# A change to a kernel

A Trainium2 kernel in Tile. Each change is traced through the code before it is run; then its result is given, and at the end why.

## The inputs

From the reference program:

~~~python
D_MODEL = 2048
BATCH = 1
SEQ = 256
DEPTH = 1
CHUNK = 64
Q_BLOCK = 128
N_MEM = 256
EPS = 1e-6
D_FF = 5504
MLA_HEADS = 8
QK_NOPE = 128
QK_ROPE = 64
V_HEAD = 128
Q_LORA = 512
KV_LORA = 256
ROPE_THETA = 10000.0
RWKV_HEADS = 16
RWKV_HEAD = 64
RWKV_WIDTH = RWKV_HEADS * RWKV_HEAD
DECAY_LORA = 64
A_LORA = 64
GATE_LORA = 128
LNX_EPS = 64e-5
MEM_HEADS = 4
MEM_HEAD = 256
N_BRANCH = 2
MLA_COLS = Q_LORA + KV_LORA + QK_ROPE
RWKV_COLS = 3 * RWKV_WIDTH + DECAY_LORA + A_LORA + GATE_LORA
GATE_COLS = N_BRANCH * D_MODEL
IN_COLS = MLA_COLS + RWKV_COLS + GATE_COLS
kernel_name = 'hybrid_mla_rwkv7_gated_macaron_layer'
~~~

The reference program's inputs, by name, type and shape:

~~~text
x: float32 [1, 256, 2048]
mem: float32 [1, 256, 2048]
positions: int32 [1, 256]
n_ffn1_pre: float32 [1, 2048]
n_ffn1_post: float32 [1, 2048]
w_ffn1_gate: float32 [1, 2048, 5504]
w_ffn1_up: float32 [1, 2048, 5504]
w_ffn1_down: float32 [1, 5504, 2048]
n_mix_pre: float32 [1, 2048]
n_mix_post: float32 [1, 2048]
w_in: float32 [1, 2048, 8256]
b_gate: float32 [1, 4096]
n_q_lat: float32 [1, 512]
w_uq: float32 [1, 512, 1536]
n_kv_lat: float32 [1, 256]
w_ukv: float32 [1, 256, 2048]
w_oa: float32 [1, 1024, 2048]
mu_shift: float32 [1, 3328]
w0: float32 [1, 1024]
w_w2: float32 [1, 64, 1024]
a0: float32 [1, 1024]
w_a2: float32 [1, 64, 1024]
w_g2: float32 [1, 128, 1024]
k_k: float32 [1, 1024]
k_a: float32 [1, 1024]
r_k: float32 [1, 16, 64]
lnx_w: float32 [1, 1024]
lnx_b: float32 [1, 1024]
w_ob: float32 [1, 1024, 2048]
w_o: float32 [1, 2048, 2048]
n_x_pre: float32 [1, 2048]
n_x_post: float32 [1, 2048]
n_mem: float32 [1, 2048]
w_cq: float32 [1, 2048, 1024]
w_ckv: float32 [1, 2048, 2048]
w_co: float32 [1, 1024, 2048]
n_ffn2_pre: float32 [1, 2048]
n_ffn2_post: float32 [1, 2048]
w_ffn2_gate: float32 [1, 2048, 5504]
w_ffn2_up: float32 [1, 2048, 5504]
w_ffn2_down: float32 [1, 5504, 2048]
~~~

## The kernel

This version passes the check below. Parts that the changes do not touch are left out, as marked.

~~~python
import math
from contextlib import ExitStack, contextmanager
import numpy as np
import concourse.bass as bass
import concourse.tile as tile
from concourse import mybir
from concourse.masks import make_identity
from concourse._compat import with_exitstack
F32 = mybir.dt.float32
F32R = mybir.dt.float32r
I32 = mybir.dt.int32
AF = mybir.ActivationFunctionType
ALU = mybir.AluOpType
AX = mybir.AxisListType
PSUM = bass.MemoryType.PSUM
P = 128
D = 2048
T = 256
NT = T // P
KD = D // P
DFF = 5504
KF = DFF // P
EPS = 1e-6
# ... lines 24 to 44 left out
NC = T // CHUNK
GP = 4
HEADS_G = 2 * GP
PAIRS = 2 * GP
LNX_EPS = 64e-5
# ... lines 50 to 65 left out
class Layer:
    def __init__(self, ctx, tc, a):
# ... lines 68 to 75 left out
        self.stat = mk("stat", 4)
# ... lines 77 to 79 left out
        self.psm = mk("psm", 4, space=PSUM)
# ... lines 81 to 88 left out
        self.mhalf = self.const.tile([P, 1], F32, tag="mhalf", name="mhalf")
        nc.gpsimd.memset(self.mhalf, -0.5)
        self.pad(self.const, 128)
        warm = self.const.tile([P, 1], F32, tag="warm", name="warm")
        nc.scalar.activation(out=warm, in_=self.mhalf, func=AF.Copy, scale=self.mhalf)
# ... lines 94 to 99 left out
        self.X = self.hpool.tile([P, NT, D], F32, tag="big", name="X")
# ... lines 101 to 105 left out
    def c(self, name, rows=P):
        o = 0
        for n, w in CST.items():
            if n == name:
                return self.cst[:rows, o : o + w]
            o += w
    @contextmanager
    def priority(self, base):
        keep = self.tc.cur_priority
        self.tc.cur_priority = base
        yield
        self.tc.cur_priority = keep
    @contextmanager
    def hot(self):
        keep = self.tc.cur_priority
        self.tc.cur_priority = self.hot_next
        yield
        self.hot_next = self.tc.cur_priority
        self.tc.cur_priority = keep
    @contextmanager
    def ahead(self, n):
        self.tc.cur_priority -= n
        yield
        self.tc.cur_priority += n
    def weave(self, hot, first, fill, second):
        at = {0: first, 1: second}
        def run(i, g):
            with self.priority(at[i]):
                v = next(g, None)
                at[i] = self.tc.cur_priority
            return v
        with self.tc.manual_schedule(engines={mybir.EngineType.PE}):
            owed = 0.0
            while (want := run(0, hot)) is not None:
                while (not want()) if callable(want) else owed < want:
# ... lines 141 to 147 left out
    def after(self, ins, prev):
        same = ins.ins.engine == prev.ins.engine
        kind = mybir.DependencyClass.NoSync if same else mybir.DependencyClass.Sync
        self.tc.add_manual_dep(
            ins.ins, prev.ins.name, mybir.DependencyInfo(kind, mybir.DependencyReason.DATA), reason="order")
    def weights(self, w, nk, c0, n, feed=None, still=False):
        nc = self.nc
        kt = WT // n
        for k in range(0, nk, kt):
# ... lines 157 to 164 left out
            for j in range(0, m, step):
# ... lines 166 to 169 left out
                with self.ahead(self.lead):
                    cast = nc.scalar.copy(out=hi[:, e], in_=raw[:, e])
                    self.last_split = nc.vector.tensor_sub(
                        out=lo[:, e], in0=raw[:, e], in1=hi[:, e].bitcast(F32))
                if self.hold:
                    for ins, prev in zip((cast, self.last_split), self.hold.pop(0)):
                        if prev is not None:
                            self.after(ins, prev)
                for i in range(j, j + step):
                    yield k + i, hi[:, i * n : (i + 1) * n], lo[:, i * n : (i + 1) * n]
# ... lines 180 to 182 left out
    def lin_ch_steps(self, w, nk, c0, n, x, evac, feed=None):
        nc = self.nc
        nt = n // P
        ps = [self.psm.tile([P, 2, T], F32, tag="mm", name="mm") for _ in range(nt)]
        for k, hi, lo in self.weights(w, nk, c0, n, feed, True):
# ... lines 188 to 195 left out
            yield k
# ... lines 197 to 201 left out
    def lin_tok(self, *args):
        for _ in self.lin_tok_steps(*args):
            pass
    def lin_tok_steps(self, w, nk, c0, n, xh, xl, evac, skew=0):
        nc = self.nc
        ps = [self.psm.tile([P, n], F32, tag="mm", name="mm") for _ in range(NT)]
        def part(x, t, k):
            return x[t][:, k, :] if isinstance(x, list) else x[:, k, t * P : (t + 1) * P]
        def step(t, k, hi, lo):
            nc.tensor.matmul(ps[t], part(xh, t, k), hi, start=(k == 0), stop=False)
            nc.tensor.matmul(ps[t], part(xh, t, k), lo, start=False, stop=False)
            self.last_mm = nc.tensor.matmul(ps[t], part(xl, t, k), hi, start=False, stop=(k == nk - 1))
        held = []
        for k, hi, lo in self.weights(w, nk, c0, n):
            if k >= nk - skew:
                held.append((k, hi, lo))
                continue
            for t in range(NT):
                step(t, k, hi, lo)
                yield k
        for t in range(NT):
            for h in held:
                step(t, *h)
            if skew:
                evac(t, ps[t])
        if not skew:
            for t in range(NT):
                evac(t, ps[t])
    def rstd(self, ss, n, half=False):
# ... lines 231 to 233 left out
        tot = self.stat.tile([P, 1], F32, tag="tot", name="tot")
        r = self.stat.tile([P, 1], F32, tag="rstd", name="rstd", bufs=8)
        add = f * EPS
        if m > 1:
            nc.vector.tensor_reduce(out=tot, in_=ss[:, : m - 1], axis=AX.X, op=ALU.add)
            nc.vector.tensor_scalar(out=tot, in0=tot, scalar1=f / n, scalar2=add, op0=ALU.mult, op1=ALU.add)
            add = tot
        nc.vector.tensor_scalar(
            out=r, in0=ss[:, m - 1 : m], scalar1=f / n, scalar2=add, op0=ALU.mult, op1=ALU.add)
        nc.gpsimd.tensor_tensor(out=r, in0=r, in1=self.mhalf, op=ALU.pow)
        return r
    def row(self, r):
        nc = self.nc
        ps = self.pss.tile([P, T], F32, tag="sm", name="rB")
        for t in range(NT):
            nc.tensor.matmul(
                ps[:, t * P : (t + 1) * P], r[t].broadcast_to([P, P]), self.ident, start=True, stop=True)
        out = self.stat.tile([P, T], F32, tag="row", name="row", bufs=2)
        nc.scalar.copy(out=out, in_=ps)
        return out
    def lazy_row(self, r):
        made = []
        def get():
            if not made:
                made.append(self.row(r() if callable(r) else r))
            return made[0]
        return get
    def sumsq(self, src, acc):
        n = src.shape[-1]
        junk = self.tmp.tile([P, 512], F32, tag="junk", name="junk")
        return self.nc.scalar.activation(out=junk[:, :n], in_=src, func=AF.Square, accum_out=acc)
    def split(self, src, hi, lo, g=None):
# ... lines 266 to 268 left out
        return (
            nc.scalar.activation(out=hi, in_=src, func=AF.Copy, scale=g),
            nc.vector.scalar_tensor_tensor(
                out=lo, in0=src, scalar=g, in1=hi.bitcast(F32), op0=ALU.mult, op1=ALU.subtract))
    def transposed(self, src, hi, lo, gain, t, k0):
        nc = self.nc
        m = src.shape[-1] // P
        pt = self.pst.tile([P, m, P], F32, tag="tr", name="tr")
        for j in range(m):
            nc.tensor.transpose(pt[:, j, :], src[:, j * P : (j + 1) * P], self.ident)
        s = slice(t * P, (t + 1) * P)
        if isinstance(hi, list):
            self.split(pt, hi[t][:, k0 : k0 + m, :], lo[t][:, k0 : k0 + m, :])
            return
        if gain is None:
            self.split(pt, hi[:, k0 : k0 + m, s], lo[:, k0 : k0 + m, s])
            return
        for j in range(m):
            self.split(pt[:, j, :], hi[:, k0 + j, s], lo[:, k0 + j, s], self.col(gain, k0 + j))
    def pre_norm(self, gain, update, spill=None, hold=False):
        nc = self.nc
        h = self.hpool.tile([P, KD, 2, T], F32R, tag="hT", name="hT", bufs=1)
        hi, lo = h[:, :, 0, :], h[:, :, 1, :]
        ss = [self.stat.tile([P, 4], F32, tag="ss", name="ss") for _ in range(NT)]
        done = []
        for c in range(4):
            s = slice(c * 512, (c + 1) * 512)
            pts = [self.pst.tile([P, 2, T], F32, tag="tr", name="tr") for _ in range(2)]
            for t in range(NT):
                new = update(t, s)
                if hold and c + t > 2:
                    self.after(new, done[c + t - 3][1])
                for j in range(4):
                    nc.tensor.transpose(
                        pts[j // 2][:, j % 2, t * P : (t + 1) * P],
                        self.X[:, t, (c * 4 + j) * P : (c * 4 + j + 1) * P], self.ident)
                if spill is not None:
                    nc.sync.dma_start(out=spill[t * P : (t + 1) * P, s], in_=self.X[:, t, s])
# ... lines 307 to 309 left out
            done.append(last)
            for t in range(NT):
                square = self.sumsq(self.X[:, t, s], ss[t][:, c : c + 1])
                if hold:
                    self.after(square, last[0])
# ... lines 315 to 318 left out
    def pre_norm_input(self, srcT, gain, pool):
        nc = self.nc
        h = pool.tile([P, KD, 2, T], F32R, tag="hT", name="hT", bufs=1)
# ... lines 322 to 329 left out
    def input_stats(self, blocks):
        made = []
        def r():
            if not made:
                ss = [self.stat.tile([P, 4], F32, tag="ss", name="ss") for _ in range(NT)]
# ... lines 335 to 340 left out
    def post_norm(self, lin, post, half):
        nc = self.nc
        y = self.hpool.tile([P, NT, D], F32, tag="big", name="y")
        ss = [self.stat.tile([P, 4], F32, tag="ss", name="ss") for _ in range(NT)]
        before = self.last_split
        r = {}
        for c in range(4):
            g = self.gp.tile([P, 512], F32, tag="g", name="g")
            s = slice(c * 512, (c + 1) * 512)
            self.after(nc.sync.dma_start(out=g, in_=post[:, s].partition_broadcast(P)), before)
# ... lines 351 to 356 left out
        def update(t, s, shared=False):
            x = self.X[:, t, s]
            if shared:
                nc.scalar.activation(out=y[:, t, s], in_=y[:, t, s], func=AF.Copy, scale=r[t])
                nc.gpsimd.tensor_add(out=x, in0=x, in1=y[:, t, s])
                return
            return nc.vector.scalar_tensor_tensor(
                out=x, in0=y[:, t, s], scalar=r[t], in1=x, op0=ALU.mult, op1=ALU.add)
        return update
    def ffn(self, normed, wg, wu, wd, post):
        nc = self.nc
        h, _, row, *feed = normed
        with self.tc.tile_pool(name="hid", bufs=1) as hid:
            mh = hid.tile([P, KF, T], F32R, tag="mh", name="mh")
            ml = hid.tile([P, KF, T], F32R, tag="ml", name="ml")
            for c0 in range(0, DFF, 256):
                n = min(256, DFF - c0)
                gate = {}
                def ev_gate(j, ps):
                    sg = hid.tile([P, T], F32, tag="sg", name="sg", bufs=2)
                    nc.vector.tensor_mul(sg, ps, row())
                    nc.scalar.activation(out=sg, in_=sg, func=AF.Silu)
                    nc.vector.tensor_mul(sg, sg, row())
                    gate[j] = sg
# ... lines 381 to 384 left out
                if c0 == 0:
                    both = (self.lin_ch_steps(wg, KD, c0, n, h, ev_gate, *feed),
                            self.lin_ch_steps(wu, KD, c0, n, h, ev_up))
                    for k in range(0, KD + 4, 4):
# ... lines 389 to 392 left out
                self.lin_ch(wg, KD, c0, n, h, ev_gate)
                self.lin_ch(wu, KD, c0, n, h, ev_up)
            return self.post_norm(
                lambda c, ev: self.lin_tok(wd, KF, c * 512, 512, mh, ml, ev, SKEW * (c == 3)), post, True)
    def rope_tables(self, tp):
# ... lines 398 to 407 left out
        for out, turn, shift in ((self.sin, 0.0, 0.0), (self.cos, 0.25, math.pi / 2)):
            k = tp.tile([P, NT, 32], F32, tag="rok", name="rok", bufs=2)
            r = tp.tile([P, NT, 32], F32, tag="ror", name="ror", bufs=2)
            nc.vector.tensor_scalar(
                out=k, in0=ang, scalar1=1.0 / (2.0 * math.pi), scalar2=turn, op0=ALU.mult, op1=ALU.add)
            nc.vector.tensor_scalar(
                out=k, in0=k, scalar1=ROUND_MAGIC, scalar2=ROUND_MAGIC, op0=ALU.add, op1=ALU.subtract)
            src = ang
            for part in TWO_PI_PARTS:
                nc.vector.scalar_tensor_tensor(
                    out=r, in0=k, scalar=-part, in1=src, op0=ALU.mult, op1=ALU.add)
                src = r
            nc.vector.tensor_scalar(
                out=r, in0=r, scalar1=shift, scalar2=3.1415925, op0=ALU.add, op1=ALU.min)
            nc.vector.tensor_scalar_max(r, r, -3.1415925)
            nc.scalar.activation(out=out, in_=r, func=AF.Sin)
    def rope(self, pool, x1, x2, o1, o2, t):
# ... lines 425 to 427 left out
        bc = lambda tb: tb[:, t, :].unsqueeze(1).broadcast_to(shape)
        cos, sin = bc(self.cos), bc(self.sin)
# ... lines 430 to 437 left out
    def latent_norm(self, pool, ps, r, n, hi, lo, gain, t):
        nc = self.nc
        ss = self.stat.tile([P, 1], F32, tag="ss1", name="ss1")
        self.sumsq(ps, ss)
        nc.vector.tensor_scalar(out=ss, in0=ss, scalar1=r[t], scalar2=r[t], op0=ALU.mult, op1=ALU.mult)
# ... lines 443 to 445 left out
        nc.scalar.activation(out=cn[:, :n], in_=ps, func=AF.Copy, scale=q)
        self.transposed(cn[:, :n], hi, lo, gain, t, 0)
    def softmax(self, pool, sc, scale):
        nc = self.nc
        n = sc.shape[-1]
        mx = self.stat.tile([P, 1], F32, tag="mx", name="mx")
        sm = self.stat.tile([P, 1], F32, tag="sm", name="sm")
        nc.vector.tensor_reduce(out=mx, in_=sc, axis=AX.X, op=ALU.max)
        nc.vector.tensor_scalar_mul(mx, mx, -scale)
        p = pool.tile([P, 256], F32, tag="p", name="p", bufs=3)
        nc.scalar.activation(out=p[:, :n], in_=sc, func=AF.Exp, bias=mx, scale=scale, accum_out=sm)
# ... lines 457 to 459 left out
    def mla_latents(self, mp, pool, normed):
        nc, w_in = self.nc, self.a["w_in"]
        h, r, _ = normed
# ... lines 463 to 469 left out
        self.lin_tok(w_in, KD, 0, 512, h[:, :, 0], h[:, :, 1],
                     lambda t, ps: self.latent_norm(mp, ps, r, 512, self.cqh, self.cql, "n_q_lat", t))
        def ev(t, ps):
            self.latent_norm(mp, ps[:, :256], r, 256, self.ckh, self.ckl, "n_kv_lat", t)
            kr = pool.tile([P, 2, 2, 32], F32, tag="kr", name="kr", bufs=2)
            x1, x2 = ps[:, 256:288].unsqueeze(1), ps[:, 288:320].unsqueeze(1)
# ... lines 476 to 483 left out
        self.lin_tok(w_in, KD, 512, 320, h[:, :, 0], h[:, :, 1], ev)
    def mla_heads(self, pool):
# ... lines 486 to 490 left out
        for c in range(4):
            psk = [self.psm.tile([P, T], F32, tag="mm", name="mm") for _ in range(2)]
            psv = [self.psm.tile([P, T], F32, tag="mm", name="mm") for _ in range(2)]
# ... lines 494 to 499 left out
                    s = slice(j * 256, j * 256 + P)
                    nc.tensor.matmul(psk[j], hi[:, s], kh[:, k, :], start=first, stop=False)
                    nc.tensor.matmul(psk[j], hi[:, s], kl[:, k, :], start=False, stop=False)
                    nc.tensor.matmul(psk[j], lo[:, s], kh[:, k, :], start=False, stop=last)
                for t in range(NT):
                    s = slice(t * P, (t + 1) * P)
                    nc.tensor.matmul(psv[t], kh[:, k, s], hv, start=first, stop=False)
                    nc.tensor.matmul(psv[t], kh[:, k, s], lv, start=False, stop=False)
                    nc.tensor.matmul(psv[t], kl[:, k, s], hv, start=False, stop=last)
# ... lines 509 to 514 stand in the diff
                qn = pool.tile([P, 2, P], F32, tag="qn", name="qn", bufs=2)
                qr = pool.tile([P, 2, 64], F32, tag="qr", name="qr", bufs=2)
                nc.scalar.copy(out=qn, in_=v[:, :, :128])
                self.rope(pool, v[:, :, 128:160], v[:, :, 160:192], qr[:, :, :32], qr[:, :, 32:], t)
                pt = self.pst.tile([P, 3, P], F32, tag="tr", name="tr")
                for j in range(2):
                    nc.tensor.transpose(pt[:, j, :], qn[:, j, :], self.ident)
                nc.tensor.transpose(pt[:, 2, :], qr.rearrange("p a b -> p (a b)"), self.ident)
                s = slice(t * P, (t + 1) * P)
                nc.scalar.copy(out=self.qnT[:, 2 * c : 2 * c + 2, s], in_=pt[:, :2, :])
                nc.vector.tensor_copy(out=self.qrT[:, c, s], in_=pt[:, 2, :])
            self.lin_tok(a["w_uq"], 4, c * 384, 384, self.cqh, self.cql, ev)
    def mla_attend(self, pool):
# ... lines 528 to 532 left out
        scale = 192.0 ** -0.5
        for h in range(8):
            pt = self.pst.tile([P, 3, P], F32, tag="tr", name="tr")
            for qb in range(NT):
# ... lines 537 to 543 left out
                p = self.softmax(pool, sc[:, :n], scale)
# ... lines 545 to 553 left out
    def rw_columns(self, pool):
# ... lines 555 to 562 left out
        ):
            so, n = COLS[src]
            nc.vector.tensor_scalar(
                out=self.k2[:, o : o + n], in0=self.cols[:, so : so + n],
                scalar1=m, scalar2=b, op0=ALU.mult, op1=ALU.add)
# ... lines 568 to 572 left out
    def shifted(self, pool, out, ps, row, mu, omu):
# ... lines 574 to 576 left out
        nc.scalar.activation(out=out, in_=x, func=AF.Copy, scale=omu)
        nc.vector.scalar_tensor_tensor(
            out=out[:, 1:], in0=x[:, : T - 1], scalar=mu, in1=out[:, 1:], op0=ALU.mult, op1=ALU.add)
# ... lines 580 to 583 left out
    def rw_proj_rk_steps(self, pool, normed, g):
        h, _, row = normed
        w_in = self.a["w_in"]
        r = pool.tile([P, GP, T], F32, tag="r", name="r")
        k = pool.tile([P, GP, T], F32, tag="k", name="k")
        for dst, base, nm in ((k, 1856, "k"), (r, 832, "r")):
            for sl in range(2):
                def ev(j, ps):
                    p = 2 * sl + j
                    self.shifted(pool, dst[:, p, :], ps, row, self.col("mu_" + nm, g * GP + p), self.col2("omu_" + nm, g * GP + p))
                for _ in self.lin_ch_steps(w_in, KD, base + g * 512 + sl * 256, 256, h, ev):
                    yield 2 * CH_US
        self.rk = r, k
    def rw_proj_lora(self, pool, normed):
        h, _, row = normed
        nc = self.nc
        self.twa = pool.tile([P, T], F32, name="twa")
        self.sg = pool.tile([P, T], F32, name="sg")
        def ev(j, ps):
            dst, nm = self.sg, ("wa", "g")[j]
            self.shifted(pool, dst, ps, row, self.col("mu_" + nm, 0), self.col2("omu_" + nm, 0))
            if j == 0:
                nc.scalar.activation(out=self.twa[:64], in_=dst[:64], func=AF.Tanh)
                nc.scalar.copy(out=self.twa[64:], in_=dst[64:])
            else:
# ... lines 609 to 617 stand in the diff
        nc.gpsimd.memset(z, 0.0)
        for c in range(2):
            nc.gpsimd.dma_start(out=self.vraw[0:1, c * 512 : (c + 1) * 512], in_=z)
        for c in range(2):
            s = slice(c * 512, (c + 1) * 512)
            mu = self.gp.tile([P, 512], F32, tag="g", name="g")
            nc.sync.dma_start(out=mu, in_=self.a["mu_v"][:, s].partition_broadcast(P))
            def ev(t, ps):
                cur = mp.tile([P, 512], F32, tag="hn", name="vc", bufs=2)
                prev = pool.tile([P, 512], F32, tag="vp", name="vp", bufs=2)
# ... lines 628 to 638 stand in the diff
        self.bk = pool.tile([P, 2, NC, GP, 64], F32, tag="bk", name="bk")
        self.wc = pool.tile([P, NC, PAIRS], F32, tag="wc", name="wc")
        self.osc = self.dram.tile([T, 1024], F32, name="osc")
    def rw_prep(self, pool, g, bon, ready):
        nc, a = self.nc, self.a
        p4 = lambda nm: pool.tile([P, GP, T], F32, tag="p4", name=nm, bufs=6)
# ... lines 645 to 651 stand in the diff
            pl = (self.pss.tile([P, 2, T], F32, tag="sm", name="lora"), self.pst.tile([P, 2, T], F32, tag="tr", name="lora"))
            for j in range(2):
                p = 2 * p2 + j
                for x in range(2):
                    q = slice(x * 64, (x + 1) * 64)
                    with self.hot():
                        nc.tensor.matmul(
                            pl[x][:, j, :], ww[q, p * P : (p + 1) * P], self.twa[q], start=True, stop=True)
            for j in range(2):
                p = 2 * p2 + j
                for x, (dst, bias) in enumerate(((lw, "hw0"), (ta, "ha0"))):
                    nc.scalar.activation(
                        out=dst[:, p, :], in_=pl[x][:, j, :], func=AF.Tanh,
                        bias=self.col2(bias, g * GP + p), scale=0.5)
        scan = pool.tile([P, NC, CHUNK], F32, tag="ww", name="scan", bufs=2)
# ... lines 667 to 669 left out
        yield ready
        r, k = self.rk
        for p in range(GP):
            nc.scalar.activation(out=kk[:, p, :], in_=k[:, p, :], func=AF.Copy, scale=self.col("k_k", g * GP + p))
        nc.vector.tensor_scalar(
            out=lw, in0=lw, scalar1=1.0, scalar2=-0.5 * KAPPA, op0=ALU.add, op1=ALU.mult)
        for p in range(GP):
            nc.vector.tensor_tensor_scan(
                out=lw[:, p, :], data0=scan, data1=lw[:, p, :], initial=0.0, op0=ALU.mult, op1=ALU.add)
        sq = p4("sq")
        nc.scalar.activation(out=sq, in_=kk, func=AF.Square)
        yield 9.0
        sel = self.c("sel").rearrange("p (a b) -> p a b", a=GP)
        ssp = self.pss.tile([P, NT, HEADS_G], F32, tag="sm", name="ssp")
        for t in range(NT):
            for p in range(GP):
                with self.hot():
                    nc.tensor.matmul(
                        ssp[:, t, :], sq[:, p, t * P : (t + 1) * P], sel[:, p, :],
                        start=(p == 0), stop=(p == GP - 1))
        rt = self.stat.tile([P, NT, HEADS_G], F32, tag="rt", name="rt")
        nc.vector.tensor_scalar_max(rt, ssp, 1e-24)
        nc.gpsimd.tensor_tensor(
            out=rt, in0=rt, in1=self.mhalf.unsqueeze(2).broadcast_to([P, NT, HEADS_G]), op=ALU.pow)
        x = pool.tile([P, NT, GP, P], F32, tag="p4", name="bych", bufs=6)
        for t in range(NT):
            for h in range(2):
                nc.vector.tensor_copy(
                    out=x[:, t, :, h * 64 : (h + 1) * 64],
                    in_=rt[:, t, h * GP : (h + 1) * GP].unsqueeze(2).broadcast_to([P, GP, 64]))
        yield 6.0
        for p2 in range(GP // 2):
# ... lines 702 to 707 left out
            nc.vector.scalar_tensor_tensor(
                out=kk[:, 2 * p2 : 2 * p2 + 2, :], in0=kk[:, 2 * p2 : 2 * p2 + 2, :], scalar=-1.0, in1=ps,
                op0=ALU.mult, op1=ALU.mult)
        kf = p4("kf")
        for p in range(GP):
            pg = g * GP + p
            nc.vector.tensor_scalar(
                out=kf[:, p, :], in0=ta[:, p, :], scalar1=self.col2("hka", pg), scalar2=self.col2("omhka", pg),
                op0=ALU.mult, op1=ALU.add)
        nc.vector.tensor_mul(k, k, kf)
        nc.vector.tensor_scalar(out=ta, in0=ta, scalar1=1.0, scalar2=-0.5, op0=ALU.add, op1=ALU.mult)
        nc.vector.tensor_mul(ta, ta, kk)
        rk = p4("rk")
        for p in range(GP):
            nc.vector.scalar_tensor_tensor(
                out=rk[:, p, :], in0=r[:, p, :], scalar=self.col("r_k", g * GP + p), in1=k[:, p, :],
                op0=ALU.mult, op1=ALU.mult)
        yield 13.0
        for t in range(NT):
# ... lines 727 to 731 left out
            nc.vector.tensor_copy(
                out=bon[:, t].rearrange("p (h b) -> p h b", h=2)[:, :, GP * g : GP * g + GP],
                in_=pb.rearrange("p (h b) -> p h b", h=2))
        e1 = pool.tile([P, GP, NC, CHUNK + 1], F32, tag="e1", name="e1")
        e2 = p4("e2")
# ... lines 737 to 739 left out
        nc.scalar.activation(out=e2, in_=lw, func=AF.Exp, scale=-1.0)
# ... lines 741 to 750 left out
    def rw_gram(self, G, g):
        nc = self.nc
        mask = self.c("gram").unsqueeze(1).broadcast_to([P, 2 * GP, 64])
        for cc in range(NC // 2):
# ... lines 755 to 764 left out
            nc.vector.tensor_mul(
                G[:, cc, g].rearrange("p e j x -> p (e j) x"), ps.rearrange("p e j x -> p (e j) x"), mask)
            nc.scalar.copy(out=self.bk[:, g, 2 * cc : 2 * cc + 2], in_=pt)
            yield 1.3
    def rw_inverse(self, pool, G):
        nc = self.nc
        C = CHUNK
        nb = 64
        LT = pool.tile([2 * nb, C, C], F32, tag="p4", name="LT", bufs=6)
        TT = pool.tile([2 * nb, C, C], F32, tag="p4", name="TT", bufs=6)
        tm = pool.tile([2 * nb, C, C], F32, tag="p4", name="tm", bufs=6)
        ld = self.dram.tile([2, NC // 2, 2, 2 * GP, C, C], F32, name="ld")
        td = self.dram.tile([2, NC // 2, 2, 2 * GP, C, C], F32, name="td")
        gv = G.rearrange("p c g e j x -> p c g (e j) x")
        for g in range(2):
            for cc in range(0, 4, 2):
                for q in range(2):
                    rows = slice(64 * q, 64 * q + C)
                    for i in range(cc, cc + 2):
                        nc.sync.dma_start(
                            out=ld[q, i, g].rearrange("b s t -> s b t"), in_=gv[rows, i, g, :, :C])
# ... lines 786 to 788 left out
        for s in range(C - 1):
            n = C - 1 - s
            sh = [2 * nb, s + 1, n]
            nc.vector.tensor_mul(
                tm[:, : s + 1, :n], TT[:, : s + 1, s : s + 1].broadcast_to(sh),
                LT[:, s : s + 1, s + 1 :].broadcast_to(sh))
            nc.vector.tensor_add(TT[:, : s + 1, s + 1 :], TT[:, : s + 1, s + 1 :], tm[:, : s + 1, :n])
        self.inverted = nc.sync.dma_start(out=td.rearrange("q c g b s t -> (q c g b) s t"), in_=TT)
        for cc in range(4):
            for q in range(2):
                rows = slice(64 * q, 64 * q + C)
                nc.sync.dma_start(
                    out=gv[rows, cc].rearrange("p g b x -> p (g b) x")[:, :, :C],
                    in_=td[q, cc].rearrange("g b s t -> s (g b) t"))
# ... lines 803 to 811 stand in the diff
        heads = [(p, h) for p in range(PAIRS) for h in range(2)]
        block = lambda rows, c, p, cols: G[rows, c // 2, p // GP, c % 2, p % GP, cols]
        at = lambda h, x: slice(64 * h + 32 * x, 64 * h + 32 * x + 32)
        flat = lambda x: x.rearrange("q p v -> q (p v)")
        S2 = pool.tile([P, 2, PAIRS, 64], F32, tag="e1", name="S")
        S = None
        self.last_o = []
        def from_values(c, uv):
            po = self.pss.tile([P, PAIRS, 64], F32, tag="sm", name="po")
            for p, h in heads:
# ... lines 822 to 827 left out
        yield 59.0
        for c in range(NC):
            uv = uvs[c]
            if c + 2 < NC:
                uvs.append(self.rw_values(pool, c + 2))
            if S is not None:
                for p, h in heads:
                    rows = self.half(h)
                    nc.tensor.matmul(
                        po[rows, p, :], self.ar[rows, p // GP, c, p % GP, :], S[rows, p, :], start=False,
                        stop=(p == PAIRS - 1))
            rhs = pool.tile([P, PAIRS, 64], F32, tag="ww", name="rhs", bufs=2)
            nc.scalar.copy(out=rhs, in_=po)
            if c:
                yield 2.0
            pu = [self.pst.tile([P, PAIRS, 64], F32, tag="tr", name="pu") for h in range(2)]
            for p, h in heads:
                rows = at(h, 0)
                nc.tensor.matmul(
                    pu[h][rows, p, :], block(rows, c, p, slice(0, 32)), rhs[rows, p, :], start=True, stop=True)
            for h, copy in enumerate((nc.scalar.copy, nc.vector.tensor_copy)):
                copy(out=flat(uv[at(h, 0)]), in_=flat(pu[h][at(h, 0)]))
            yield 2.2
            if c < NC - 1:
                pn = self.pst.tile([P, PAIRS, 64], F32, tag="tr", name="pn")
                for p, h in heads:
                    rows = self.half(h)
                    nc.tensor.matmul(
                        pn[rows, p, :], self.bk[rows, p // GP, c, p % GP, :], uv[rows, p, :], start=True, stop=True)
                Sn = S2[:, c % 2]
                w = self.wc[:, c].unsqueeze(2).broadcast_to([P, PAIRS, 64])
                if S is None:
                    nc.vector.tensor_mul(Sn, pn, w)
                else:
                    nc.vector.tensor_add(Sn, S, pn)
                    self.last_S = nc.vector.tensor_mul(Sn, Sn, w)
            for p, h in heads:
# ... lines 865 to 873 left out
            for h in range(2):
                last = nc.gpsimd.dma_start(
                    out=self.osc[c * CHUNK : (c + 1) * CHUNK, h * 512 : (h + 1) * 512], in_=flat(o[at(h, 1)]))
            self.last_o.append(last)
            if c < NC - 1:
                yield 1.4
    def rw_scale(self, pool, t, h, bon, behind):
        nc, a = self.nc, self.a
        cs = slice(h * 512, (h + 1) * 512)
        ts = slice(t * P, (t + 1) * P)
        H = HEADS_G
        rows = pool.tile([P, 2, 512], F32, tag="p4", name="lnx", bufs=6)
        for j, n in enumerate(("lnx_w", "lnx_b")):
# ... lines 887 to 921 stand in the diff
        b = self.gp.tile([P, 512], F32, tag="g", name="g")
        nc.sync.dma_start(out=b, in_=self.a["b_gate"][:, c * 512 : (c + 1) * 512].partition_broadcast(P))
        def ev(t, ps):
            x = pool.tile([P, 512], F32, tag="hn", name="gt", bufs=2)
            nc.vector.scalar_tensor_tensor(out=x, in0=ps, scalar=r[t], in1=b, op0=ALU.mult, op1=ALU.add)
            nc.scalar.activation(out=x, in_=x, func=AF.Tanh, scale=0.5)
            use(t, x)
        for _ in self.lin_tok_steps(self.a["w_in"], KD, 4160 + c * 512, 512, h[:, :, 0], h[:, :, 1], ev):
            yield TOK_US
# ... lines 931 to 933 left out
    def out_a_steps(self, ya, blocks=range(4)):
        for c in blocks:
            s = slice(c * 512, (c + 1) * 512)
            for _ in self.lin_tok_steps(
                    self.a["w_oa"], 8, c * 512, 512, self.oTh, self.oTl,
                    lambda t, ps: self.nc.scalar.copy(out=ya[:, t, s], in_=ps)):
                yield TOK_US
    def mix(self, normed, xsp, stop=None):
# ... lines 942 to 944 left out
        with tc.tile_pool(name="mixp", bufs=1) as mp:
            self.cst = mp.tile([P, NCST], F32, name="cst")
            nc.scalar.dma_start(out=self.cst, in_=a["cst"])
            self.pad(mp, 96)
            with tc.tile_pool(name="mla", bufs=1) as pool:
                self.rope_tables(pool)
                self.rw_columns(mp)
                self.mla_latents(mp, pool, normed)
                self.rw_proj_lora(mp, normed)
                self.rw_proj_v(mp, pool, normed)
                self.pad(mp, 320)
                self.mla_heads(pool)
                self.mla_attend(pool)
                rk = self.rw_proj_rk(mp, normed, 0)
            if stop == "ya":
                self.out_a(ya)
                self.X = ya
                return
            with tc.tile_pool(name="rwkv", bufs=1) as pool:
                bon = mp.tile([P, NT, 2 * PAIRS], F32, name="bon")
                self.rw_alloc(pool)
                base = tc.cur_priority
                self.hot_next, B, C, E = base, base + 20000, base + 60000, base + 100000
                zh, zl, found = [], [], set()
                def z_tiles(where, *tags):
                    for x, tag in zip((zh, zl), tags):
                        x.append(where.tile([P, 8, P], F32R, tag=tag, name="z"))
                def fill():
                    yield from self.out_a_steps(ya, range(2))
                    yield from self.rw_proj_rk_steps(mp, normed, 1)
                    found.add("rk")
                    yield from self.out_a_steps(ya, range(2, 4))
                    found.add("ya")
                    for c in range(8):
                        s = slice(c % 4 * 512, (c % 4 + 1) * 512)
                        def use0(t, x):
                            nc.vector.scalar_tensor_tensor(
                                out=ya[:, t, s], in0=x, scalar=1.0, in1=ya[:, t, s], op0=ALU.add, op1=ALU.mult)
                        def use1(t, x):
                            nc.gpsimd.dma_start(out=t1d[t * P : (t + 1) * P, s], in_=x)
                        yield from self.gate_steps(mp, normed, c, use0 if c < 4 else use1)
                def rwkv():
                    yield from self.rw_prep(pool, 0, bon, 0.0)
                    yield from self.rw_prep(pool, 1, bon, lambda: "rk" in found)
                    yield lambda: "ya" in found
                    yield 2.0
                    G = self.hpool.tile([P, NC // 2, 2, 2, GP, 64], F32, tag="big", name="G")
                    tc.cur_priority = base
# ... lines 993 to 1034 stand in the diff
                self.lead = LEAD
                tc.cur_priority = E + 20000
                m2 = self.hpool.tile([P, KD, 2, T], F32R, tag="hT", name="mT", bufs=1)
                mh, ml = m2[:, :, 0], m2[:, :, 1]
                if stop == "yb":
                    self.X = self.hpool.tile([P, NT, D], F32, tag="big", name="yb")
                for c in range(4):
                    s = slice(c * 512, (c + 1) * 512)
                    def ev(t, ps):
                        if stop == "yb":
                            return nc.scalar.copy(out=self.X[:, t, s], in_=ps)
                        t1 = pool.tile([P, 2, 512], F32, tag="p4", name="t1", bufs=6)
                        nc.gpsimd.dma_start(out=t1[:, 0, :], in_=t1d[t * P : (t + 1) * P, s])
                        m = t1[:, 1, :]
                        nc.vector.scalar_tensor_tensor(
                            out=m, in0=t1[:, 0, :], scalar=1.0, in1=ps, op0=ALU.add, op1=ALU.mult)
# ... lines 1051 to 1053 left out
                    self.lin_tok(a["w_ob"], 8, c * 512, 512, zh, zl, ev)
# ... lines 1055 to 1063 left out
        self.X = self.hpool.tile([P, NT, D], F32, tag="big", name="X")
        for t in range(NT):
            self.after(nc.sync.dma_start(out=self.X[:, t, :], in_=xsp[t * P : (t + 1) * P, :]), self.last_mm)
        return self.post_norm(
            lambda c, ev: self.lin_tok(a["w_o"], KD, c * 512, 512, mh, ml, ev, SKEW * (c == 3)), a["n_mix_post"], False)
    def xattn(self, update):
        nc, a, tc = self.nc, self.a, self.tc
        with tc.tile_pool(name="xat", bufs=1) as pool:
# ... lines 1072 to 1075 left out
            def kv(h):
                self.lin_ch(a["w_ckv"], KD, h * 512, 256, mem,
                            lambda j, ps: nc.vector.tensor_mul(kT[:, 2 * h + j, :], ps, mrow()),
                            feed if h == 0 else None)
                self.lin_tok(a["w_ckv"], KD, h * 512 + 256, 256, mem[:, :, 0], mem[:, :, 1],
                             lambda t, ps: nc.scalar.activation(
                                 out=v[:, t, h * 256 : (h + 1) * 256], in_=ps, func=AF.Copy, scale=mr()[t]))
            for h in range(2):
                kv(h)
            base = tc.cur_priority
            with self.priority(base + 1000):
                for h in range(2, 3):
                    kv(h)
                after = tc.cur_priority
            hq, _, row = self.pre_norm("n_x_pre", update)
            tc.cur_priority = after
            o = pool.tile([P, 2, 8, T], F32R, name="oT")
            def query(h):
                q = pool.tile([P, 2, T], F32, tag="q", name="q", bufs=4)
                self.lin_ch(a["w_cq"], KD, h * 256, 256, hq,
# ... lines 1096 to 1117 left out
            qs.append(query(2))
            attend(1, qs[1])
            qs.append(query(3))
# ... lines 1121 to 1123 left out
            return self.post_norm(
                lambda c, ev: self.lin_tok(a["w_co"], 8, c * 512, 512, o[:, 0], o[:, 1], ev, SKEW * (c == 3)), a["n_x_post"], False)
    def store(self, update):
        for t in range(NT):
            for c in (3, 0, 1, 2):
                s = slice(c * 512, (c + 1) * 512)
                update(t, s, c == 3)
                self.nc.sync.dma_start(out=self.a["out"][t * P : (t + 1) * P, s], in_=self.X[:, t, s])
@with_exitstack
def layer(ctx: ExitStack, tc, a, stop=None):
    L = Layer(ctx, tc, a)
    def block(t, c):
        if c % 2 == 0:
            s = slice(c * 512, (c + 2) * 512)
            load = tc.nc.sync.dma_start(out=L.X[:, t, s], in_=a["x"][t * P : (t + 1) * P, s])
            L.after(load, L.last_split)
        return L.X[:, t, c * 512 : (c + 1) * 512]
    h, feed = L.pre_norm_input(a["xT"], "n_ffn1_pre", L.hpool)
    normed = (h, *L.input_stats(block), feed)
    update = L.ffn(normed, a["w_ffn1_gate"], a["w_ffn1_up"], a["w_ffn1_down"], a["n_ffn1_post"])
# ... lines 1144 to 1154 left out
    normed = L.pre_norm("n_ffn2_pre", update, hold=True)
    update = L.ffn(normed, a["w_ffn2_gate"], a["w_ffn2_up"], a["w_ffn2_down"], a["n_ffn2_post"])
    L.store(update)
_WEIGHTS = (
    "w_ffn1_gate", "w_ffn1_up", "w_ffn1_down", "w_in", "w_uq", "w_ukv", "w_oa", "w_w2", "w_a2", "w_g2", "w_ob",
    "w_o", "w_cq", "w_ckv", "w_co", "w_ffn2_gate", "w_ffn2_up", "w_ffn2_down",
)
_CUTS = {
    "w_ffn1_gate": 256, "w_ffn1_up": 256, "w_ffn1_down": 512, "w_uq": 384, "w_ukv": 512, "w_oa": 512, "w_ob": 512,
    "w_in": [512, 320] + [256] * 8 + [512] * 2 + [256] + [512] * 8,
# ... lines 1165 to 1167 left out
def _tiles(w, cuts):
# ... lines 1169 to 1171 left out
    for n in cuts:
        kt = WT // n
        for k in range(0, nk, kt):
            out.append(w[k * P : (k + kt) * P, c0 : c0 + n].reshape(-1, P, n).transpose(1, 0, 2).reshape(-1))
# ... lines 1176 to 1178 left out
def _layout(inputs):
    f = lambda n: np.ascontiguousarray(np.asarray(inputs[n]))
    arr = {"x": f("x")[0], "mem": f("mem")[0], "positions": f("positions")[0].reshape(NT, P).T}
    for n in ("x", "mem"):
        arr[n + "T"] = arr[n].T.reshape(KD, P, T).transpose(1, 0, 2)
# ... lines 1184 to 1187 left out
    mu = f("mu_shift")[0]
    heads = np.arange(1024).reshape(2 * GP, 2, 64).transpose(1, 0, 2).reshape(-1)
    arr["w_in"] = np.concatenate([arr["w_in"][:, :2880], arr["w_in"][:, 2880 + heads], arr["w_in"][:, 3904:]], axis=1)
    arr["mu_v"] = mu[2048:3072][heads].reshape(1, -1)
    arr["w_ob"] = arr["w_ob"][heads]
    for n in ("w_g2", "lnx_w", "lnx_b"):
        arr[n] = arr[n][:, heads]
# ... lines 1195 to 1197 left out
    for n in COLS:
        v = {"mu_r": mu[:1024], "mu_k": mu[1024:2048], "mu_wa": mu[3072:3200], "mu_g": mu[3200:3328]}.get(n)
        v = f(n)[0].reshape(-1) if v is None else v
        cols.append(v.reshape(-1, P).T)
    arr["cols"] = np.concatenate(cols, axis=1)
# ... lines 1203 to 1218 left out
~~~

## The check

Each version is built for the chip and then run in the instruction-level simulator with its race detector on. The run must end, and the outputs must be finite and agree with the reference within bounds. A version can fail by a data race, a semaphore race, a deadlock, NaN or inf, wrong values, a read of memory that it has not written, or a refusal by the build. The simulator fills memory that was never written with NaN and refuses most reads of bytes that still belong to an earlier tile. Tile gives a tile its slot at its first write; tiles of one tag take their slots in the order in which the code first writes them, while other ready work may be reordered; a deadlock over slots is found when the kernel is built.

## Change 1, to the kernel above

~~~diff
--- before.py
+++ after.py
@@ -509,6 +509,8 @@
             for j in range(2):
                 nc.scalar.copy(out=self.knT[:, 2 * c + j, :], in_=psk[j])
                 nc.scalar.copy(out=self.mv[:, j, c * 256 : (c + 1) * 256], in_=psv[j])
+            if c == 1:
+                self.do_later()
         for c in range(4):
             def ev(t, ps):
                 v = ps.rearrange("p (h c) -> p h c", c=192)
@@ -609,9 +611,14 @@
                 nc.scalar.activation(out=dst, in_=dst, func=AF.Tanh, scale=0.5)
                 nc.vector.tensor_scalar(out=dst, in0=dst, scalar1=0.5, scalar2=0.5, op0=ALU.mult, op1=ALU.add)
         self.lin_ch(self.a["w_in"], KD, 3904, 256, h, ev)
+    def do_later(self):
+        for f in self.later:
+            f()
+        self.later = []
     def rw_proj_v(self, mp, pool, normed):
         h, r, _ = normed
         nc = self.nc
+        self.later = []
         self.vraw = self.dram.tile([T + 1, 1024], F32, name="vraw")
         self.vsh = self.dram.tile([T, 1024], F32, name="vsh")
         z = mp.tile([1, 512], F32, tag="hn", name="vz", bufs=2)
@@ -628,11 +635,15 @@
                 nc.scalar.activation(out=cur, in_=ps, func=AF.Copy, scale=r[t])
                 nc.gpsimd.dma_start(out=self.vraw[1 + t * P : 1 + (t + 1) * P, s], in_=cur)
                 nc.gpsimd.dma_start(out=prev, in_=self.vraw[t * P : (t + 1) * P, s])
-                nc.vector.tensor_sub(prev, prev, cur)
-                nc.vector.tensor_mul(prev, prev, mu)
-                nc.vector.tensor_add(prev, prev, cur)
-                nc.gpsimd.dma_start(out=self.vsh[t * P : (t + 1) * P, s], in_=prev)
-            self.lin_tok(self.a["w_in"], KD, 2880 + c * 512, 512, h[:, :, 0], h[:, :, 1], ev)
+                def shift():
+                    self.after(nc.vector.tensor_sub(prev, prev, cur), self.last_split)
+                    nc.vector.tensor_mul(prev, prev, mu)
+                    nc.vector.tensor_add(prev, prev, cur)
+                    nc.gpsimd.dma_start(out=self.vsh[t * P : (t + 1) * P, s], in_=prev)
+                self.later.append(shift)
+            for k in self.lin_tok_steps(self.a["w_in"], KD, 2880 + c * 512, 512, h[:, :, 0], h[:, :, 1], ev):
+                if k == 8:
+                    self.do_later()
     def rw_alloc(self, pool):
         self.pad(pool, 384)
         self.ar = pool.tile([P, 2, NC, GP, 64], F32, tag="ar", name="ar")
@@ -645,7 +656,7 @@
         ww = pool.tile([P, 512], F32, tag="ww", name="ww", bufs=2)
         cs = slice(g * 512, (g + 1) * 512)
         nc.gpsimd.dma_start(out=ww[:64], in_=a["w_w2"][:, cs])
-        nc.gpsimd.dma_start(out=ww[64:], in_=a["w_a2"][:, cs])
+        self.small = nc.gpsimd.dma_start(out=ww[64:], in_=a["w_a2"][:, cs])
         yield 8.0
         lw, ta, kk = p4("lw"), p4("ta"), p4("kk")
         for p2 in range(GP // 2):
@@ -803,9 +814,11 @@
     def rw_values(self, pool, c):
         uv = pool.tile([P, PAIRS, 64], F32, tag="uv", name="uv", bufs=3)
         for h in range(2):
-            self.nc.gpsimd.dma_start(
+            load = self.nc.gpsimd.dma_start(
                 out=uv[64 * h + 32 : 64 * h + 64].rearrange("s p v -> s (p v)"),
                 in_=self.vsh[c * CHUNK : (c + 1) * CHUNK, h * 512 : (h + 1) * 512])
+            if c < 3:
+                self.after(load, self.small)
         return uv
     def rw_chain(self, pool, G):
         nc = self.nc
@@ -887,35 +900,52 @@
             self.after(nc.gpsimd.dma_start(out=rows[:, j, :], in_=a[n][:, cs].partition_broadcast(P)), behind)
         ab = pool.tile([P, 2, 512], F32, tag="p4", name="ab", bufs=6)
         self.after(nc.gpsimd.dma_start(out=ab[:, 1, :], in_=self.vsh[ts, cs]), behind)
-        v = ab[:, 1, :].rearrange("p (h v) -> p h v", v=64)
-        scaled = nc.vector.tensor_mul(v, v, bon[:, t, h * H : (h + 1) * H].unsqueeze(2).broadcast_to([P, H, 64]))
-        self.after(scaled, self.last_S)
-        nc.vector.tensor_add(ab[:, 1, :], ab[:, 1, :], rows[:, 1, :])
-        pg = self.psm.tile([P, 512], F32, tag="mm", name="pg")
-        nc.tensor.matmul(pg, self.sg[:, ts], self.wg2[:, cs], start=True, stop=True)
-        self.after(nc.vector.tensor_mul(ab[:, 0, :], rows[:, 0, :], pg), self.last_S)
-        nc.vector.tensor_mul(ab[:, 1, :], ab[:, 1, :], pg)
-        return ab
-    def rw_group_norm(self, pool, t, h, ab):
+        def arithmetic():
+            v = ab[:, 1, :].rearrange("p (h v) -> p h v", v=64)
+            scaled = nc.vector.tensor_mul(
+                v, v, bon[:, t, h * H : (h + 1) * H].unsqueeze(2).broadcast_to([P, H, 64]))
+            self.after(scaled, self.last_S)
+            nc.vector.tensor_add(ab[:, 1, :], ab[:, 1, :], rows[:, 1, :])
+            pg = self.psm.tile([P, 512], F32, tag="mm", name="pg")
+            nc.tensor.matmul(pg, self.sg[:, ts], self.wg2[:, cs], start=True, stop=True)
+            self.after(nc.vector.tensor_mul(ab[:, 0, :], rows[:, 0, :], pg), self.last_S)
+            nc.vector.tensor_mul(ab[:, 1, :], ab[:, 1, :], pg)
+            yield ab
+        return arithmetic()
+    def rw_group_norm(self, pool, t, ab):
         nc = self.nc
         H = HEADS_G
-        ov = pool.tile([P, 2, 512], F32, tag="p4", name="ov", bufs=6)
-        nc.gpsimd.dma_start(out=ov[:, 0, :], in_=self.osc[t * P : (t + 1) * P, h * 512 : (h + 1) * 512])
-        o, sq = (ov[:, j, :].rearrange("p (h v) -> p h v", v=64) for j in range(2))
+        ovs = []
+        for h in range(2):
+            ov = pool.tile([P, 2, 512], F32, tag="p4", name="ov", bufs=6)
+            nc.gpsimd.dma_start(out=ov[:, 0, :], in_=self.osc[t * P : (t + 1) * P, h * 512 : (h + 1) * 512])
+            ovs.append(ov)
+        heads = lambda ov, j: ov[:, j, :].rearrange("p (h v) -> p h v", v=64)
         bc = lambda x: x.unsqueeze(2).broadcast_to([P, H, 64])
-        mean = self.stat.tile([P, H], F32, tag="gm", name="gm")
-        var = self.stat.tile([P, H], F32, tag="gv", name="gv")
-        nc.vector.tensor_reduce(out=mean, in_=o, axis=AX.X, op=ALU.add)
-        nc.vector.tensor_scalar_mul(mean, mean, 1.0 / 64)
-        nc.vector.tensor_sub(o, o, bc(mean))
-        nc.scalar.activation(out=sq, in_=o, func=AF.Square)
-        nc.vector.tensor_reduce(out=var, in_=sq, axis=AX.X, op=ALU.add)
-        nc.vector.tensor_scalar(out=var, in0=var, scalar1=1.0 / 64, scalar2=LNX_EPS, op0=ALU.mult, op1=ALU.add)
-        nc.gpsimd.tensor_tensor(out=var, in0=var, in1=self.mhalf.broadcast_to([P, H]), op=ALU.pow)
-        nc.vector.tensor_mul(o, o, bc(var))
-        nc.vector.tensor_mul(ov[:, 0, :], ov[:, 0, :], ab[:, 0, :])
-        nc.vector.tensor_add(ov[:, 0, :], ov[:, 0, :], ab[:, 1, :])
-        return ov[:, 0, :]
+        yield
+        behind = self.last_S if t == 0 else self.last_split
+        var = []
+        for ov in ovs:
+            o, sq = heads(ov, 0), heads(ov, 1)
+            mean = self.stat.tile([P, H], F32, tag="gm", name="gm")
+            var.append(self.stat.tile([P, H], F32, tag="gv", name="gv"))
+            self.after(nc.vector.tensor_reduce(out=mean, in_=o, axis=AX.X, op=ALU.add), behind)
+            nc.vector.tensor_scalar_mul(mean, mean, 1.0 / 64)
+            nc.vector.tensor_sub(o, o, bc(mean))
+            nc.vector.tensor_mul(sq, o, o)
+            nc.vector.tensor_reduce(out=var[-1], in_=sq, axis=AX.X, op=ALU.add)
+            nc.vector.tensor_scalar(
+                out=var[-1], in0=var[-1], scalar1=1.0 / 64, scalar2=LNX_EPS, op0=ALU.mult, op1=ALU.add)
+            nc.gpsimd.tensor_tensor(out=var[-1], in0=var[-1], in1=self.mhalf.broadcast_to([P, H]), op=ALU.pow)
+        yield
+        behind = self.last_S if t == 0 else self.last_split
+        for h, ov in enumerate(ovs):
+            o = heads(ov, 0)
+            self.after(nc.vector.tensor_mul(o, o, bc(var[h])), behind)
+            nc.vector.tensor_mul(ov[:, 0, :], ov[:, 0, :], ab[t, h][:, 0, :])
+            nc.vector.tensor_add(ov[:, 0, :], ov[:, 0, :], ab[t, h][:, 1, :])
+        self.normed = [ov[:, 0, :] for ov in ovs]
+        yield
     def gate_steps(self, pool, normed, c, use):
         nc = self.nc
         h, r, _ = normed
@@ -993,42 +1023,50 @@
                     for g in range(2):
                         yield from self.rw_gram(G, g)
                     self.rw_inverse(pool, G)
-                    keep = tc.cur_priority
-                    tc.cur_priority = E
-                    self.wg2 = pool.tile([P, 1024], F32, tag="p4", name="wg2", bufs=6)
-                    self.after(nc.gpsimd.dma_start(out=self.wg2, in_=a["w_g2"]), self.inverted)
-                    E2 = tc.cur_priority
-                    tc.cur_priority = keep
-                    ab, z = {}, {}
+                    E2, ab, scale, norm = E, {}, {}, {}
                     def low(f, *args):
                         nonlocal E2
                         with self.priority(E2):
                             v = f(*args)
                             E2 = tc.cur_priority
                         return v
-                    chain = self.rw_chain(pool, G)
-                    for i, want in enumerate(chain):
-                        if len(self.last_o) == 2 and (0, 0) not in ab:
+                    def behind_chunk(n):
+                        if n == 1:
+                            self.wg2 = pool.tile([P, 1024], F32, tag="p4", name="wg2", bufs=6)
+                            self.after(nc.gpsimd.dma_start(out=self.wg2, in_=a["w_g2"]), self.last_o[0])
+                        if n in (1, 7):
                             for h in range(2):
-                                ab[0, h] = low(self.rw_scale, pool, 0, h, bon, self.inverted)
-                        if len(self.last_o) == 4 and (0, 0) not in z:
+                                scale[n // 7, h] = self.rw_scale(pool, n // 7, h, bon, self.last_o[n - 1])
+                        if n == 3:
                             for h in range(2):
-                                z[0, h] = low(self.rw_group_norm, pool, 0, h, ab[0, h])
-                        if len(self.last_o) == 6 and not zh:
-                            low(z_tiles, mp, "r", "k")
+                                ab[0, h] = next(scale[0, h])
+                        if n == 4:
+                            norm[0] = self.rw_group_norm(pool, 0, ab)
+                        if n in (4, 5, 6):
+                            next(norm[0])
+                        if n == 7:
+                            z_tiles(mp, "r", "k")
                             for h in range(2):
-                                low(self.transposed, z[0, h], zh, zl, None, 0, 4 * h)
-                        if len(self.last_o) == 7 and (1, 0) not in ab:
-                            for h in range(2):
-                                ab[1, h] = low(self.rw_scale, pool, 1, h, bon, self.last_o[5])
+                                self.transposed(self.normed[h], zh, zl, None, 0, 4 * h)
+                    seen = 0
+                    for want in self.rw_chain(pool, G):
+                        if len(self.last_o) > seen:
+                            seen = len(self.last_o)
+                            low(behind_chunk, seen)
                         yield want
                     tc.cur_priority = E2
+                    norm[1] = self.rw_group_norm(pool, 1, ab)
+                    next(norm[1])
                     for h in range(2):
-                        z[1, h] = self.rw_group_norm(pool, 1, h, ab[1, h])
+                        ab[1, h] = next(scale[1, h])
+                    yield 10.0
+                    next(norm[1])
+                    yield 7.0
+                    next(norm[1])
                     z_tiles(pool, "ar", "bk")
-                    yield 26.0
+                    yield 9.0
                     for h in range(2):
-                        self.transposed(z[1, h], zh, zl, None, 1, 4 * h)
+                        self.transposed(self.normed[h], zh, zl, None, 1, 4 * h)
                         yield 5.0
                 self.lead = FIRST
                 self.weave(rwkv(), C, fill(), B)
~~~

### Trace

1. The hunks, in order.
- `mla_heads`: after the copies of chunk `c == 1`, a new `self.do_later()`.
- `rw_proj_lora` / `rw_proj_v`: new `do_later`, new list `self.later`.
- `ev` in `rw_proj_v`: the sub, mul, add and the store to `self.vsh` move into a closure `shift`, appended to `self.later`. `lin_tok` becomes a loop over `lin_tok_steps` that calls `do_later` at `k == 8`. Touches tags `vp` (2 bufs), `hn` (2 bufs), `g`, and the DRAM tiles `vraw` and `vsh`.
- `rw_prep`: `self.small` names the `ww[64:]` DMA.
- `rw_values`: for `c < 3`, the load of `uv` gets an edge from `self.small`.
- `rw_scale`: its arithmetic becomes a generator. Tag `p4` (6 bufs), one `mm` PSUM tile.
- `rw_group_norm`: both heads at once, in three stages. Tags `p4`, `gm`, `gv`; the square moves to VectorE.
- `rwkv()`: `wg2`, scale, norm and transposes are driven by the length of `last_o`.

2. `mla_heads`: the added call runs whatever is in `self.later`. `mix` calls `rw_proj_v` before `mla_heads` in the same `mla` pool, so the list exists and the `vp` tiles of `pool` are still inside their pool. The name closes.

3. `rw_proj_v`, timing of the calls. `lin_tok_steps` with `skew=0` calls `evac(t, ps[t])` for t = 0 and 1 after the last k, KD = 16.
- First trip, c = 0: at `k == 8` the list is empty. After k = 15, `ev` runs for t = 0 and t = 1 and appends two closures. The list length is 2 on leaving the trip.
- Second trip, c = 1: `yield k` comes once per t, so k = 8 comes twice. The first runs the two closures of c = 0 and empties the list; the second finds nothing. After k = 15 two more closures are appended.
- Those two run in `mla_heads` after its chunk 1.
Every closure runs exactly once, so no work is dropped.

4. Does each closure still name the right data when it runs? `shift` uses `prev`, `cur`, `t`, `mu`, `s`. `cur = mp.tile(...)`, `prev = pool.tile(...)` and the argument `t` are locals of one call to `ev`, so each closure has its own. `mu` and `s` are different. They are assigned in the body of `rw_proj_v`, by `s = slice(c * 512, (c + 1) * 512)` and `mu = self.gp.tile([P, 512], F32, tag="g", name="g")`. The printed body of `ev` assigns neither, and `def shift():` binds neither as a default. Python looks them up when `shift` runs.

5. With numbers. The closures from c = 0 run in trip c = 1 at k = 8. By then `s` is `slice(512, 1024)` and `mu` is the second tile.
- c = 0, t = 0: `prev` and `cur` hold columns 0 to 511 of rows 0 to 127, are mixed with `mu_v[512:1024]`, and are stored to `vsh[0:128, 512:1024]`.
- c = 0, t = 1: the same into `vsh[128:256, 512:1024]`.
- c = 1, t = 0 and 1, run in `mla_heads`: the same two regions are stored again, now with the right values.
So columns 512 to 1023 end correct, since the later store of the same bytes is a tracked write after write, and columns 0 to 511 of `vsh` receive no store at all. Before the change the store ran inside `ev`, while `s` still was the trip's own slice.

6. Is there another writer of `vsh[:, 0:512]`? The tile is created in `rw_proj_v` by `self.dram.tile([T, 1024], F32, name="vsh")`. The store in `shift` is its only printed write; the zeros from `z` go to `vraw[0:1, ...]`. The readers are `rw_values` and `rw_scale`. Nothing printed fills the first half.

7. First read. `rw_values(pool, c)` with h = 0 loads `self.vsh[c * CHUNK : (c + 1) * CHUNK, 0 : 512]` into `uv[32:64]`. The bytes are simply unwritten and hold the NaN fill. The DMA reads them as the source of `uv`; the chain multiplies by `uv` into `po`, which feeds `rhs`, the state and `o`. `rw_scale` reads the same half for h = 0. A matmul spreads a NaN over its whole contraction, so nothing masks it.

8. Slots of the deferred tiles. The c = 0 closures hold two `vp` and two `hn` tiles until k = 8 of c = 1, and the next `vp` and `hn` tiles are written only after k = 15. The c = 1 closures hold two of each until `mla_heads`; the printed `mla_heads` lines write neither tag. Each `after(..., self.last_split)` names an instruction already issued in program order. No cycle here.

9. `rw_values`: `self.small` is set in `rw_prep`, which has run for g = 0 and 1 before `rw_chain`. The edge points backward and closes.

10. `p4` in the tail, 6 slots.
- n = 1: `wg2`, `rows`, `ab`, `rows`, `ab` make 5.
- n = 4: the `rows` tiles are free after n = 3, so `wg2`, two `ab` and two `ov` make 5.
- n = 7: `wg2` and two `ov` are live, and four tiles are wanted. The fourth waits for the first `ov`, released by the transposes, which do not need it.
- After the chain: `wg2` and the four scale tiles make 5, the first `ov` is the sixth, and the second waits for a `rows` tile. That is freed by `next(scale[1, h])` on VectorE and TensorE, which do not need the second `ov`.
The waits have a way out, by the printed lines.

11. Operands. `nc.vector.tensor_mul(sq, o, o)` reads and writes SBUF only, legal for VectorE. The `pow` on GpSimd stays in SBUF, and the Trainium skill's PSUM page bars that engine only from PSUM. `pg` is read by VectorE as its one PSUM input. `self.last_S` is set from the chunk 1 step onward, before n = 3. `ab[t, h]` is looked up at stage three, after `next(scale[...])` in both halves. These close.

12. Weighing. The late lookup of `s` and `mu` is certain on every schedule: half of `vsh` is never stored, and the chain loads it. No stale-owner refusal arises; the NaN fill surfaces in the chain and the output. A direct report of an unwritten read is the nearest alternative. The slot waits are possible faults only. The forecast is NaN on the way.

Verdict before the run: it produces NaN or inf (chance of passing: 4 in 100).

### Result

The version produced NaN or inf.

~~~text
NonfiniteError: vsh_6383 has 16384 nan elements, 100%
~~~

## Trying a fix

Step 5 found it. The 16384 NaN elements of `vsh_6383` are 32 rows × 512 columns, one `rw_values` load with h = 0 from the half never stored. Binding `s` and `mu` when `shift` is defined gives each closure its own trip's pair.

~~~diff
--- before.py
+++ after.py
@@ -636,5 +636,5 @@
                 nc.gpsimd.dma_start(out=self.vraw[1 + t * P : 1 + (t + 1) * P, s], in_=cur)
                 nc.gpsimd.dma_start(out=prev, in_=self.vraw[t * P : (t + 1) * P, s])
-                def shift():
+                def shift(s=s, mu=mu):
                     self.after(nc.vector.tensor_sub(prev, prev, cur), self.last_split)
                     nc.vector.tensor_mul(prev, prev, mu)
~~~

`ev` runs before its trip ends, so the defaults capture the right slice and tile, and the four closures store four distinct quarters of `vsh`. The first `mu` tile now stays live until `k == 8` of the next trip, beside the second one. That needs two slots of tag `g`, whose count is left out; with one, the second load could wait in a cycle. The slot waits of the tail, not yet exercised to the end, are the other risk. Both look small. Chance of passing: 88 in 100.

The patched version passed the check.

The run confirms that the patch cures the fault and that the slots of `g`, `vp` and `hn` suffice for it; no chip ran the patched version. Nothing of the change is given up, and no order is added. The forecast's "not yet exercised to the end" is loose for slot deadlocks: the build finds those, and the failing version had passed it. The try's `rw_values` as reader rests on the size alone, so it is likely only.

## Why change 1 failed

The deciding rule is Python's: a free name in a closure is looked up when the closure is called. It is applied here to the code, and the run bears it out. Before the change the same four statements ran inside `ev`, within the trip that had set both names.

By the code a chip would be harmed too (not run): half of the values would be whatever DRAM held.

The trace in hindsight. Steps 4 to 6 decided it, and they hold. Step 12 is false in "the NaN fill surfaces in the chain and the output": the message names `vsh` itself, so the report is on the loaded source. Step 7's path through `po` rests on the left-out body of `from_values`; step 8's "write neither tag" covers only printed lines. The slot waits of step 10 are unchanged in the patched version, so the pass settles that no deadlock arises there in the build or simulator. Step 8 did not count the `g` slots: with its own `mu` bound, each closure of c = 0 keeps the first `mu` tile in use into the next trip, and the pass shows that there is room.

To carry over. When work inside a loop is moved into a closure that is called later, list each free name it uses and check whether the loop assigns that name again before the call, then check which bytes the stores really cover.
